# A change to a kernel

A Trainium2 kernel in Tile for eight cores. Each change is traced through the code before it is run; then its result is given, and at the end why.

## The inputs

From the reference program:

~~~python
D_MODEL = 1024
BATCH = 1
SEQ = 1024
DEPTH = 1
MEM_LEN = 256
SSM_WIDTH = D_MODEL // 2
SSM_GROUP = 16
SSM_GROUPS = SSM_WIDTH // SSM_GROUP
SSM_STATE = 64
SSM_LOG_STEP_MIN = math.log(1e-3)
SSM_LOG_STEP_MAX = math.log(1e-1)
GLA_WIDTH = D_MODEL - SSM_WIDTH
GLA_HEADS = 4
GLA_DV = GLA_WIDTH // GLA_HEADS
GLA_DK = GLA_DV // 2
GLA_KEY_WIDTH = GLA_HEADS * GLA_DK
GLA_GATE_RANK = 16
GLA_TAU = 16.0
GLA_CHUNK = 16
MIX_WIDTH = SSM_WIDTH + GLA_WIDTH
IN_COLS = SSM_WIDTH + 2 * GLA_KEY_WIDTH + 2 * GLA_WIDTH + GLA_GATE_RANK
MEM_HEADS = 4
MEM_HEAD_DIM = D_MODEL // MEM_HEADS
D_FF = 4 * D_MODEL
DN_ALPHA = (2.0 * DEPTH) ** 0.25
DN_BETA = (8.0 * DEPTH) ** -0.25
LN_EPS = 1e-5
kernel_name = "hybrid_s5_gla_memxattn_deepnorm"
~~~

The reference program's inputs, by name, type and shape, before any split over the cores:

~~~text
x: bfloat16 [1, 1024, 1024]
mem: bfloat16 [1, 256, 1024]
emb_ln_g: bfloat16 [1024]
emb_ln_b: bfloat16 [1024]
mem_ln_g: bfloat16 [1024]
mem_ln_b: bfloat16 [1024]
w_in: bfloat16 [1, 1024, 2064]
ssm_lam_re: bfloat16 [1, 32, 64]
ssm_lam_im: bfloat16 [1, 32, 64]
ssm_log_step: bfloat16 [1, 32]
ssm_b_re: bfloat16 [1, 32, 64, 16]
ssm_b_im: bfloat16 [1, 32, 64, 16]
ssm_c_re: bfloat16 [1, 32, 16, 64]
ssm_c_im: bfloat16 [1, 32, 16, 64]
ssm_d: bfloat16 [1, 32, 16]
w_glu: bfloat16 [1, 512, 512]
b_glu: bfloat16 [1, 512]
w_gate_up: bfloat16 [1, 16, 256]
b_gate: bfloat16 [1, 256]
gla_norm_g: bfloat16 [1, 512]
w_out: bfloat16 [1, 1024, 1024]
ln1_g: bfloat16 [1, 1024]
ln1_b: bfloat16 [1, 1024]
w_mq: bfloat16 [1, 1024, 1024]
w_mkv: bfloat16 [1, 1024, 2048]
w_mo: bfloat16 [1, 1024, 1024]
ln2_g: bfloat16 [1, 1024]
ln2_b: bfloat16 [1, 1024]
w_ff1: bfloat16 [1, 1024, 4096]
w_ff2: bfloat16 [1, 4096, 1024]
ln3_g: bfloat16 [1, 1024]
ln3_b: bfloat16 [1, 1024]
~~~

## The kernel

This version passes the check below.

~~~python
import math
import ml_dtypes
import numpy as np
import concourse.bass as bass
from concourse import mybir
F32 = mybir.dt.float32
BF16 = mybir.dt.bfloat16
F16 = mybir.dt.float16
U16 = mybir.dt.uint16
ACT = mybir.ActivationFunctionType
ALU = mybir.AluOpType
AX = mybir.AxisListType
ALPHA = 2.0 ** 0.25
EPS = 1e-5
GROUPS = [list(range(8))]
NM = 9 + 128
def input_shard_spec():
    every = ("core_a", "core_b", "hbm")
    grouped = {
        k: (None, every, None) for k in ("ssm_lam_re", "ssm_lam_im", "ssm_d")
    }
    grouped.update(
        {k: (None, every, None, None) for k in ("ssm_b_re", "ssm_b_im", "ssm_c_re", "ssm_c_im")}
    )
    return {
        "x": (None, every, None),
        "w_mkv": (None, None, every),
        "ssm_log_step": (None, every),
        **grouped,
    }
def bc(ap, axis, n):
    a = ap.unsqueeze(axis)
    shape = list(a.shape)
    shape[axis] = n
    return a.to_broadcast(shape)
def kernel(tc, ins, outs):
    nc = tc.nc
    out = outs[0]
    p = np.arange(128)
    ident_np = np.eye(128, dtype=np.float32)
    sel_np = np.zeros((128, 2, 2, 128), np.float32)
    sel_np[p, p // 64, 0, p % 64] = 1
    sel_np[p, p // 64, 1, 64 + p % 64] = 1
    sel_bf = sel_np.reshape(128, 512).astype(ml_dtypes.bfloat16)
    ident_bf = ident_np.astype(ml_dtypes.bfloat16)
    j, i = p[:, None], p[None, :]
    m0 = ((j // 16 == i // 16) & (j <= i)).astype(np.uint16)
    m1 = (j // 16 < i // 16).astype(np.uint16)
    tt, tp = p[None, :], p[:, None]
    def between(lo, hi):
        return ((tp > lo) & (tp <= hi)).astype(np.float32)
    dm = [between(tt // 16 * 16 + 7, tt) - between(tt, tt // 16 * 16 + 7)]
    for s_ in (64, 32, 16):
        rf_ = tt // (2 * s_) * (2 * s_) + s_ - 1
        dm.append(between(rf_, tt) + between(tt, rf_))
    dm += [between(tt * 0 - 1, tt), between(tt, tt * 0 + 127)]
    dm_np = np.concatenate(dm, 1).astype(ml_dtypes.bfloat16)
    cb_np = np.concatenate([ident_bf.view(np.uint16), m0, m1, sel_bf.view(np.uint16)], 1)
    mult = np.concatenate([np.arange(9), 8 * np.arange(128)]).astype(np.float32)
    mult_np = mult[None, :]
    pid_np = (7 - np.arange(8)[None, :] < np.arange(8)[:, None]).astype(np.float32)
    cb_d = nc.inline_tensor(cb_np, name="c_u16")
    mult_d = nc.inline_tensor(mult_np, name="c_mult")
    pid_d = nc.inline_tensor(pid_np, name="c_pid")
    dm_d = nc.inline_tensor(dm_np.view(np.uint16), name="c_dm")
    from contextlib import ExitStack
    with ExitStack() as es:
        cst = es.enter_context(tc.sbuf_pool(name="cst", bufs=1))
        wp = es.enter_context(tc.sbuf_pool(name="wp", bufs=1))
        big = es.enter_context(tc.sbuf_pool(name="big", bufs=5))
        wk = es.enter_context(tc.sbuf_pool(name="wk", bufs=1))
        sm = es.enter_context(tc.sbuf_pool(name="sm", bufs=2))
        ps = es.enter_context(tc.psum_pool(name="ps", bufs=1))
        es_a = ExitStack()
        wa = es_a.enter_context(tc.sbuf_pool(name="wa", bufs=1))
        def bank(dtype=F32, shape=(128, 512)):
            return ps.tile(list(shape), dtype, name="bank", tag="bank", bufs=4)
        def acc1(n, shape=(128, 512)):
            return ps.tile(list(shape), F32, name="acc%d" % n, tag="acc%d" % n, bufs=1)
        def trb(dt=BF16):
            return ps.tile([128, 8, 128], dt, name="trb", tag="trb", bufs=2)
        def after(later, first, sync=False):
            tc.add_manual_dep(later.ins, first.ins.name, mybir.DependencyInfo(
                mybir.DependencyClass.Sync if sync else mybir.DependencyClass.NoSync, mybir.DependencyReason.DATA),
                reason="order")
        zero = cst.tile([128, 512], BF16, name="zero")
        mhalf = cst.tile([128, 4], F32, name="mhalf")
        ones = cst.tile([128, 128], F32, name="ones")
        Sh = wa.tile([128, 2, 2, 132], BF16, name="Sh")
        nc.vector.memset(zero[:], 0.0)
        nc.vector.memset(mhalf[:], -0.5)
        nc.vector.memset(ones[:], 1.0)
        nc.vector.memset(Sh[:, :, :, 0:4], 0.0)
        dummy = cst.tile([128, 1], F32, name="dummy")
        V, G, A, PE = nc.vector, nc.gpsimd, nc.scalar, nc.tensor
        def table(func):
            A.activation(dummy[:], zero[:, 0:1], func)
        def warm(n, t=None):
            t = bank() if t is None else t
            for _ in range(n):
                PE.matmul(t[:], zero[:, 0:128], zero[:], start=True, stop=True)
        vecs = [("emb_ln_g", 8), ("emb_ln_b", 8), ("mem_ln_g", 8), ("mem_ln_b", 8), ("ln1_g", 8),
                ("ln1_b", 8), ("ln2_g", 8), ("ln2_b", 8), ("b_glu", 4), ("gla_norm_g", 4)]
        col, r0 = {}, 0
        prow0 = cst.tile([16, 128], BF16, name="prow0")
        prow1 = cst.tile([56, 128], BF16, name="prow1")
        pload = {}
        for n, (k, m) in enumerate(vecs):
            if n == 2:
                r0 = 32
            col[k] = r0
            src = ins[k]
            src = (src[:] if len(src.shape) == 1 else src[0]).rearrange("(a b) -> a b", b=128)
            pload[k] = ((prow0[r0:r0 + m, :] if n < 2 else prow1[r0 - 32:r0 - 32 + m, :]), src)
            r0 += m
        def load_vec(k, eng):
            return eng.dma_start(out=pload[k][0], in_=pload[k][1])
        x_sb = wa.tile([128, 1024], BF16, name="x_sb")
        lr_b = cst.tile([128, 2], BF16, name="lr_b")
        li_b = cst.tile([128, 2], BF16, name="li_b")
        ls_b = cst.tile([128, 4], BF16, name="ls_b")
        multb = cst.tile([128, NM], F32, name="multb")
        cb = cst.tile([128, 384], U16, name="cb")
        cbs = cst.tile([128, 512], U16, name="cbs")
        bb = cst.tile([128, 2, 2, 16], BF16, name="bb")
        cc0 = cst.tile([64, 2, 64], BF16, name="cc0")
        wgu = cst.tile([17, 256], BF16, name="wgu")
        dsk = cst.tile([128, 1], BF16, name="dsk")
        dmx = cst.tile([128, 6, 128], U16, name="dmx")
        dmat = dmx[:].rearrange("p a b -> p (a b)").bitcast(BF16)
        pidm = cst.tile([128, 8], F32, name="pidm")
        ident = cb[:, 0:128].bitcast(BF16)
        mk = cb[:, 128:384]
        sel = cbs[:].bitcast(BF16).rearrange("p (h a b) -> p h a b", h=2, a=2)
        st_v = "(q a) s -> (a s) q"
        A.dma_start(out=ls_b[:], in_=ins["ssm_log_step"][0:1, :].to_broadcast([128, 4]))
        A.dma_start(out=li_b[:], in_=ins["ssm_lam_im"][0].rearrange(st_v, a=2))
        A.dma_start(out=cb[:, 0:384], in_=cb_d[:, 0:384])
        A.dma_start(out=multb[:], in_=mult_d[0:1, :].to_broadcast([128, NM]))
        nc.sync.dma_start(out=x_sb[:], in_=ins["x"][0])
        nc.sync.dma_start(out=lr_b[:], in_=ins["ssm_lam_re"][0].rearrange(st_v, a=2))
        load_vec("emb_ln_g", nc.sync)
        load_vec("emb_ln_b", nc.sync)
        for ri, sfx in enumerate(("re", "im")):
            G.dma_start(out=bb[:, ri], in_=ins["ssm_b_" + sfx][0].rearrange("(q a) s h -> (a s) q h", a=2))
        w_in = ins["w_in"][0].rearrange("(k p) c -> p k c", p=128)
        win_a = big.tile([128, 8, 1024], BF16, name="win_a", tag="w")
        win_u, win_qk = win_a[:, :, 0:512], win_a[:, :, 512:1024]
        win_b = big.tile([128, 8, 1024], BF16, name="win_b", tag="w")
        win_v, win_r = win_b[:, :, 0:512], win_b[:, :, 512:1024]
        win_g = wp.tile([128, 8, 16], BF16, name="win_g")
        issued = []
        tiny = []
        def load(dst, src):
            d = nc.sync.dma_start(out=dst, in_=src)
            if len(issued) >= 4:
                tc.add_manual_dep(d.ins, issued[-4].ins.name, mybir.DependencyInfo(
                    mybir.DependencyClass.Sync, mybir.DependencyReason.DATA), reason="few loads in flight")
            issued.append(d)
            if tiny:
                tiny.pop(0)()
        def load2(dst, src, n=4):
            w = dst.shape[1] // n
            for h in range(n):
                load(dst[:, h * w:h * w + w], src[:, h * w:h * w + w])
        load2(win_u, w_in[:, :, 0:512], 2)
        for ri, sfx in enumerate(("re", "im")):
            nc.sync.dma_start(out=cc0[:, ri], in_=ins["ssm_c_" + sfx][0].rearrange("g h s -> (g h) s"))
        nc.sync.dma_start(out=win_g[:], in_=w_in[:, :, 2048:2064])
        nc.sync.dma_start(out=wgu[0:16, :], in_=ins["w_gate_up"][0])
        nc.sync.dma_start(out=wgu[16:17, :], in_=ins["b_gate"][0:1, :])
        load2(win_qk, w_in[:, :, 512:1024])
        nc.sync.dma_start(out=dmx[:].rearrange("p a b -> p (a b)"), in_=dm_d[:, :])
        for a in range(2):
            nc.sync.dma_start(out=dsk[a * 64:a * 64 + 64], in_=ins["ssm_d"][0].rearrange("g h -> (g h)").unsqueeze(1))
        tiny += [lambda k=k: load_vec(k, nc.sync) for k, _ in vecs[2:]]
        tiny.append(lambda: nc.sync.dma_start(out=cbs[:], in_=cb_d[:, 384:896]))
        load2(win_v, w_in[:, :, 1024:1536])
        load2(win_r, w_in[:, :, 1536:2048])
        mem_sb = wa.tile([128, 2, 1024], BF16, name="mem_sb")
        load2(mem_sb[:], ins["mem"][0].rearrange("(a p) d -> p a d", p=128), 2)
        wkv = wp.tile([128, 8, 256], BF16, name="wkv")
        load2(wkv[:], ins["w_mkv"][0].rearrange("(k p) c -> p k c", p=128), 2)
        wglu = wp.tile([128, 4, 512], BF16, name="wglu")
        load2(wglu[:], ins["w_glu"][0].rearrange("(k p) c -> p k c", p=128), 2)
        def load_big(src, name, pool=None):
            t = (pool or big).tile([128, 8, 1024], BF16, name=name, tag="w")
            load2(t, src, 8)
            return t
        kp = "(k p) c -> p k c"
        w_out = load_big(ins["w_out"][0].rearrange(kp, p=128), "w_out")
        w_mq = load_big(ins["w_mq"][0].rearrange(kp, p=128), "w_mq")
        w_mo = load_big(ins["w_mo"][0].rearrange(kp, p=128), "w_mo")
        ff1_d = ins["w_ff1"][0].rearrange(kp, p=128)
        ff2_d = ins["w_ff2"][0].rearrange(kp, p=128)
        g3 = cst.tile([128, 1024], BF16, name="g3")
        b3 = cst.tile([128, 1024], BF16, name="b3")
        nc.sync.dma_start(out=g3[0:1, :], in_=ins["ln3_g"][0:1])
        nc.sync.dma_start(out=b3[0:1, :], in_=ins["ln3_b"][0:1])
        def ln_stats(halves):
            st = sm.tile([128, 2, 6], F32, name="ln_st")
            for h in range(2):
                V.bn_stats(st[:, h], halves[h])
            mv = sm.tile([128, 2], F32, name="ln_mv")
            V.bn_aggr(mv[:], st[:].rearrange("p a b -> p (a b)"))
            return mv
        def rstd(dst, var, eps):
            V.tensor_scalar(var, var, eps, None, ALU.add)
            G.tensor_tensor(dst, var, mhalf[:, 0:1], ALU.pow)
        def ln_norm(halves, eps, after=None, dve=False):
            mv = ln_stats(halves)
            rs = sm.tile([128, 2], F32, name="ln_rs")
            rstd(rs[:, 0:1], mv[:, 1:2], eps)
            xh = sm.tile([128, 1024], F16, name="ln_xh")
            if dve:
                after()
                for h in range(2):
                    V.tensor_scalar(xh[:, h * 512:h * 512 + 512], halves[h], mv[:, 0:1], rs[:, 0:1], ALU.subtract, ALU.mult)
                return xh, None
            V.tensor_scalar(rs[:, 1:2], mv[:, 0:1], -1.0, None, ALU.mult)
            A.activation(xh[:, 512:1024], halves[1], ACT.Identity, bias=rs[:, 1:2])
            V.tensor_scalar(xh[:, 0:512], halves[0], mv[:, 0:1], None, ALU.subtract)
            dg = sm.tile([128, 128], F16, name="ln_dg")
            V.tensor_scalar(dg[:], idh[:], rs[:, 0:1], None, ALU.mult)
            return xh, dg[:]
        def to_T(xh, g, b, name, dst=None, split=(0, 2, 4, 6), mid=None):
            xh, dg = xh
            o = {}
            if dg is None:
                t = {e: trb(F16) for e in (True, False) if (split if e else len(split) < 8)}
                for k in range(8):
                    o[k] = t[k in split][:, k, :]
                    PE.transpose(o[k], xh[:, k * 128:(k + 1) * 128], idh[:])
            else:
                t = [ps.tile([128, 4, 128], F32, name="trb", tag="trb", bufs=2) for _ in range(2)]
                for k in range(8):
                    o[k] = t[k % 2][:, k // 2, :]
                    PE.matmul(o[k], xh[:, k * 128:(k + 1) * 128], dg, start=True, stop=True)
            if mid is not None:
                mid()
            h = dst if dst is not None else wk.tile([128, 8, 128], F16, name=name, tag={"h2T": "yT"}.get(name, name))[:]
            for k in range(8):
                gc = pcol[:, col[g] + k:col[g] + k + 1]
                bcl = pcol[:, col[b] + k:col[b] + k + 1]
                if k in split:
                    V.tensor_scalar(h[:, k, :], o[k], gc, bcl, ALU.mult, ALU.add)
                else:
                    A.activation(h[:, k, :], o[k], ACT.Identity, bias=bcl, scale=gc)
            return h
        uT = wk.tile([128, 8, 64], BF16, name="uT")
        kvg = wk.tile([128, 8, 512], F16, name="kvg")
        NU = 256 + 4
        stg = wk.tile([128, 8, NU], BF16, name="stg")
        gR = wk.tile([128, 8, 64], BF16, name="gR")
        NOUT = 4
        OW = 1024 // NOUT
        es1 = ExitStack()
        cc = es1.enter_context(tc.collective(replica_groups=GROUPS, sems=4,
                                             shared_outs=[uT[:], kvg[:], stg[:], gR[:]]))
        sems = cc.sems
        ms = ExitStack()
        ET = mybir.EngineType
        ms.enter_context(tc.manual_schedule(engines={ET.PE, ET.DVE, ET.Activation, ET.Pool, ET.SP}))
        glr = wa.tile([17, 128], F16, name="glr")
        G.memset(glr[:], 1.0)
        EXt = wa.tile([128, 2, 1216], BF16, name="EX")
        CXt = wa.tile([128, 2, 1216], BF16, name="CX")
        rho = wa.tile([128, 2, 2, 128], F32, name="rho")
        G.memset(EXt[:].bitcast(F32), 0.0)
        G.memset(rho[:], 0.0)
        warm(10)
        idh = cst.tile([128, 128], F16, name="idh")
        pcol = cst.tile([128, 96], F32, name="pcol")
        def small(name, shape=(128, 2)):
            return cst.tile(list(shape), F32, name=name)
        lr, li, stp, zr, th, tmp2, thr = (small(n) for n in ("lr", "li", "stp", "zr", "th", "tmp2", "thr"))
        den, t1, t2, nr, fr, fi = (small(n) for n in ("den", "t1", "t2", "nr", "fr", "fi"))
        ste = small("ste", (128, 4))
        MAGIC = 1.5 * 2.0 ** 23
        C1 = 6.28125
        C2 = 2 * math.pi - 6.28125
        mg = wa.tile([128, 2, 9], F32, name="mg")
        def s5_first():
            V.tensor_copy(idh[:], ident)
            V.tensor_copy(lr[:], lr_b[:])
            V.tensor_copy(li[:], li_b[:])
        def s5_scalars():
            A.activation(ste[:], ls_b[:], ACT.Exp)
            stv = ste[:].rearrange("p (q a) -> p q a", a=2)
            for a in range(2):
                V.tensor_copy(stp[a * 64:a * 64 + 64], stv[a * 64:a * 64 + 64, :, a])
            V.tensor_tensor(th[:], li[:], stp[:], ALU.mult)
            V.tensor_tensor(zr[:], lr[:], stp[:], ALU.mult)
            for q in range(2):
                A.activation(mg[:, q], multb[:, 0:9], ACT.Exp, scale=zr[:, q:q + 1])
        pt = bank(BF16, (128, 1024))
        PE.transpose(pt[:, 0:16], prow0[:], ident[0:16, 0:16])
        warm(2)
        xh = ln_norm([x_sb[:, 0:512], x_sb[:, 512:1024]], EPS, after=s5_first, dve=True)
        V.tensor_copy(pcol[:, 0:16], pt[:, 0:16])
        s5_scalars()
        hT = to_T(xh, "emb_ln_g", "emb_ln_b", "hT", split=(2, 6), mid=lambda: warm(4))
        table(ACT.Sin)
        V.tensor_scalar(tmp2[:], th[:], 1.0 / (2 * math.pi), MAGIC, ALU.mult, ALU.add)
        V.tensor_tensor(t1[:], lr[:], lr[:], ALU.mult)
        V.tensor_scalar(tmp2[:], tmp2[:], MAGIC, None, ALU.subtract)
        V.tensor_tensor(t2[:], li[:], li[:], ALU.mult)
        V.scalar_tensor_tensor(thr[:], tmp2[:], -C1, th[:], ALU.mult, ALU.add)
        V.tensor_tensor(den[:], t1[:], t2[:], ALU.add)
        V.scalar_tensor_tensor(thr[:], tmp2[:], -C2, thr[:], ALU.mult, ALU.add)
        V.reciprocal(den[:], den[:])
        V.tensor_scalar(thr[:], thr[:], 1.0 / (2 * math.pi), None, ALU.mult)
        for q in range(2):
            G.tensor_scalar(rho[:, q, :, 1:128], bc(ones[:, 0:127], 1, 2), mg[:, q, 8:9], None, ALU.mult)
        G.memset(CXt[:].bitcast(F32), 0.0)
        qx = wa.tile([128, 2, 2, 128], BF16, name="qx")
        G.memset(qx[:].bitcast(F32), 0.0)
        pid = nc.gpsimd.partition_id()
        G.dma_start(out=pidm[:], in_=pid_d[bass.ds(pid, 1), :].to_broadcast([128, 8]))
        ang = wa.tile([128, 2, 2, NM], F32, name="ang", tag="f2", bufs=5)
        angt = wa.tile([128, 2, 2, NM], F32, name="angt", tag="f2", bufs=5)
        for a in range(2):
            for q in range(2):
                V.tensor_scalar(ang[:, a, q], multb[:], thr[:, q:q + 1], 0.25 * a, ALU.mult, ALU.add)
        V.tensor_scalar(angt[:], ang[:], MAGIC, MAGIC, ALU.add, ALU.subtract)
        V.tensor_tensor(ang[:], ang[:], angt[:], ALU.subtract)
        sc_t = wa.tile([128, 2, 2, NM], F32, name="sc_t")
        pu = [bank(F32, (128, 2, 128)) for _ in range(2)]
        for n, k in enumerate((0, 1, 2, 3, 4, 5, 6, 7)):
            for m in range(4):
                PE.matmul(pu[m // 2][:, m % 2, :], win_u[:, k, m * 128:(m + 1) * 128], hT[:, k, :],
                          start=(n == 0 and m % 2 == 0), stop=(n == 7 and m % 2 == 1), skip_group_check=True)
        A.activation(sc_t[:], ang[:], ACT.Sin, scale=6.2831845)
        uS = wa.tile([128, 8, 64], BF16, name="uS")
        for mh in range(2):
            for par in range(2):
                for a in range(2):
                    src = pu[mh][a * 64:a * 64 + 64].rearrange("p m (t b) -> p m t b", b=2)[:, :, :, 1 - par]
                    dst = uS[par * 64:par * 64 + 64].rearrange("p (m a) t -> p m a t", a=2)[:, 2 * mh:2 * mh + 2, a, :]
                    (V.tensor_copy if mh else A.copy)(dst, src)
        cc.remote_dma_broadcast_einops(uT[:], uS[:], remote_sem=sems[0], rearrange="R p S f -> S p R f")
        cc.wait_inc(sems[0], 16, acquire=[uT[:]])
        pC = bank(BF16, (128, 1024))
        for ri in range(2):
            for g2 in range(2):
                PE.transpose(pC[g2 * 64:g2 * 64 + 64, ri * 64:ri * 64 + 64], cc0[:, ri, :], ident[0:64, 0:64])
        pg = bank(F32, (128, 512))
        for k in range(8):
            PE.matmul(pg[0:16, 0:128], win_g[:, k, :], hT[:, k, :], start=(k == 0), stop=(k == 7))
        Cs = wa.tile([128, 2, 2, 16], F32, name="Cs")
        Cn = wa.tile([128, 2, 2, 16], F32, name="Cn")
        pCv = pC[:, 0:128].rearrange("p (r q a h) -> p r q a h", r=2, q=2, a=2)
        def c_copy(g2):
            pr = slice(g2 * 64, g2 * 64 + 64)
            V.tensor_copy(Cs[pr], pCv[pr, :, :, g2, :])
        PW = wa.tile([128, 2, 2, 9], F32, name="PW")
        V.tensor_tensor(PW[:, 0], sc_t[:, 1, :, 0:9], mg[:], ALU.mult)
        V.tensor_tensor(PW[:, 1], sc_t[:, 0, :, 0:9], mg[:], ALU.mult)
        table(ACT.Softplus)
        ar, ai = PW[:, 0, :, 1], PW[:, 1, :, 1]
        V.tensor_scalar(nr[:], ar, 1.0, None, ALU.subtract)
        V.tensor_tensor(t2[:], ai, li[:], ALU.mult)
        V.tensor_copy(glr[0:16, :], pg[0:16, 0:128])
        V.tensor_tensor(t1[:], nr[:], lr[:], ALU.mult)
        V.tensor_tensor(zr[:], ai, lr[:], ALU.mult)
        c_copy(0)
        V.tensor_tensor(fr[:], t1[:], t2[:], ALU.add)
        V.tensor_tensor(th[:], nr[:], li[:], ALU.mult)
        c_copy(1)
        V.tensor_tensor(fr[:], fr[:], den[:], ALU.mult)
        G.tensor_scalar(Cn[:], Cs[:], -1.0, None, ALU.mult)
        V.tensor_tensor(fi[:], zr[:], th[:], ALU.subtract)
        Bd = wa.tile([128, 2, 2, 16], F32, name="Bd")
        tb = [wa.tile([128, 2, 16], F32, name="tb%d" % n) for n in range(4)]
        frb, fib = bc(fr[:], 2, 16), bc(fi[:], 2, 16)
        V.tensor_tensor(tb[0][:], bb[:, 0], frb, ALU.mult)
        V.tensor_tensor(fi[:], fi[:], den[:], ALU.mult)
        V.tensor_tensor(tb[2][:], bb[:, 1], frb, ALU.mult)
        V.tensor_tensor(tb[1][:], bb[:, 1], fib, ALU.mult)
        V.tensor_tensor(tb[3][:], bb[:, 0], fib, ALU.mult)
        V.tensor_tensor(Bd[:, 0], tb[0][:], tb[1][:], ALU.subtract)
        V.tensor_tensor(Bd[:, 1], tb[2][:], tb[3][:], ALU.add)
        kT = wa.tile([128, 2, 128], BF16, name="kT")
        def qk_half(n, hp, pq):
            c0 = n * 256 + hp * 128
            for k in range(8):
                PE.matmul(pq[:, hp, :], win_qk[:, k, c0:c0 + 128], hT[:, k, :], start=(k == 0), stop=(k == 7))
        pq = bank(F32, (128, 2, 128))
        qk_half(0, 0, pq)
        pG = bank(F32, (128, 512))
        PE.matmul(pG[:, 0:256], glr[:], wgu[:], start=True, stop=True)
        ga = wa.tile([128, 256], F32, name="ga")
        gk = wa.tile([128, 256], F32, name="gk")
        gkh = wa.tile([128, 2, 256], BF16, name="gkh")
        A.activation(ga[:], pG[:, 0:256], ACT.Softplus, scale=-1.0)
        table(ACT.Exp)
        qk_half(0, 1, pq)
        for h2 in range(2):
            sl = slice(h2 * 64, h2 * 64 + 64)
            A.activation(qx[sl, :, h2, :], pq[sl], ACT.Copy, scale=64.0 ** -0.5)
        pq = bank(F32, (128, 2, 128))
        for hp in range(2):
            qk_half(1, hp, pq)
        A.copy(kT[:], pq[:])
        ff1 = [load_big(ff1_d[:, :, 0:1024], "ff1_0")]
        EX, CX = (t[:, :, 0:1152].rearrange("p r (q k c) -> p r q k c", q=2, c=64) for t in (EXt, CXt))
        w1, w2, w3, w4 = (wa.tile([128, 2, 9, 16], F32, name="w%d" % n) for n in range(1, 5))
        def spread(V, w1, w2, dst, ri, s0, nk, a_r, a_i, x0, x1, op, parts=(0, 1)):
            if 0 in parts:
                V.tensor_tensor(w1[:, :, 0:nk], bc(a_r, 3, 16), bc(x0, 2, nk), ALU.mult)
                V.tensor_tensor(w2[:, :, 0:nk], bc(a_i, 3, 16), bc(x1, 2, nk), ALU.mult)
            if 1 not in parts:
                return
            for g2 in range(2):
                pr = slice(g2 * 64, g2 * 64 + 64)
                dv = dst[pr, ri].rearrange("p (q f) -> p q f", q=2)[:, :, s0 * 64:(s0 + nk) * 64]
                dv = dv.rearrange("p q (k c) -> p q k c", c=64)[:, :, :, g2 * 16:g2 * 16 + 16]
                V.tensor_tensor(dv, w1[pr, :, 0:nk], w2[pr, :, 0:nk], op)
        er, ei = PW[:, 0, :, 0:8], PW[:, 1, :, 0:8]
        dd = cst.tile([128, 2, 64], BF16, name="dd")
        for par in range(2):
            G.tensor_scalar(dd[:, par], ident[:, 64 - 64 * par:128 - 64 * par], dsk[:], None, ALU.mult)
        spread(G, w3, w4, CXt, 1, 0, 9, PW[:, 0], PW[:, 1], Cn[:, 1], Cn[:, 0], ALU.add)
        Fq = wa.tile([128, 5, 2, 2, 128], BF16, name="Fq")
        Fk = wa.tile([128, 5, 2, 128], BF16, name="Fk")
        sc = wa.tile([128, 4, 128], BF16, name="sc")
        G.memset(Fq[:, 3].bitcast(F32), 0.0)
        G.memset(Fk[:, 3].bitcast(F32), 0.0)
        cx0 = (CXt, 0, 0, 9, PW[:, 0], PW[:, 1], Cs[:, 0], Cs[:, 1], ALU.subtract)
        spread(G, w3, w4, *cx0)
        spread(V, w1, w2, EXt, 0, 1, 8, er, ei, Bd[:, 0], Bd[:, 1], ALU.subtract)
        WX = wk.tile([128, 2, 4, 2, 128], BF16, name="WX", tag="A8")
        def wx_half(ri, copy):
            t = trb()
            for n in range(8):
                i2, q = n // 2, n % 2
                PE.transpose(t[:, n, :], EX[:, ri, q, 1 + 2 * i2:3 + 2 * i2, :].rearrange("p k c -> p (k c)"), ident)
            copy(WX[:, ri].rearrange("p a b d -> p (a b) d"), t[:])
        wx_half(0, A.copy)
        V.tensor_scalar(gk[:], ga[:], -1.0 / 16, -10.0, ALU.mult, ALU.max)
        V.tensor_copy(gkh[:, 0], gk[:])
        V.tensor_tensor(gkh[:, 1], gk[:], gkh[:, 0], ALU.subtract)
        E = wa.tile([128, 7, 2, 128], BF16, name="E")
        stS = wk.tile([128, NU], BF16, name="stS")
        pB = bank(F32, (128, 2, 2, 128))
        for hp in range(2):
            for n in range(2):
                PE.matmul(pB[:, hp].rearrange("p a b -> p (a b)"), gkh[:, n, hp * 128:hp * 128 + 128], dmat[:, 512:768],
                          start=(n == 0), stop=(n == 1))
        A.activation(E[:, 5:7].rearrange("p a h b -> p h a b"), pB[:], ACT.Exp)
        dB = wa.tile([128, 2], F32, name="dB")
        A.activation(dB[:], pB[:, :, 0, 127], ACT.Exp)
        pv = bank()
        v = wa.tile([128, 4, 128], BF16, name="v")
        def v_part(ks):
            for k in ks:
                PE.matmul(pv[:], hT[:, k, :], win_v[:, k, :], start=(k == 0), stop=(k == 7))
        v_part(range(4))
        spread(V, w1, w2, EXt, 1, 1, 8, er, ei, Bd[:, 1], Bd[:, 0], ALU.add)
        V.tensor_tensor(Fk[:, 4], kT[:], E[:, 6], ALU.mult)
        wx_half(1, A.copy)
        tk = trb()
        for hp in range(2):
            PE.transpose(tk[:, hp, :], Fk[:, 4, hp, :], ident)
        khat = wa.tile([128, 2, 128], BF16, name="khat")
        V.tensor_copy(khat[:], tk[:, 0:2, :])
        V.tensor_copy(stS[:, 256:258], dB[:])
        V.tensor_tensor(stS[:, 258:260], dB[:], stS[:, 256:258], ALU.subtract)
        uj = uT[:].rearrange("p r (c i) -> p i (r c)", i=4)
        cosT = sc_t[:, 1, :, 9:NM]
        sinT = sc_t[:, 0, :, 9:NM]
        z1 = wa.tile([128, 2, 2, 128], F32, name="z1", tag="f2", bufs=5)
        z2 = wa.tile([128, 2, 2, 128], F32, name="z2", tag="f2", bufs=5)
        Z = wa.tile([128, 2, 2, 128], F32, name="Z", tag="f2", bufs=5)
        Sg = wa.tile([128, 2, 2, 128], F32, name="Sg", tag="f2", bufs=5)
        fl = "p a b c -> p (a b c)"
        def px_half(ri):
            pX = bank(F32, (128, 2, 128))
            for q in range(2):
                for i2 in range(4):
                    PE.matmul(pX[:, q, :], WX[:, ri, i2, q, :], uj[:, 3 - i2, :], start=(i2 == 0), stop=(i2 == 3))
            return pX
        pX = px_half(0)
        V.tensor_tensor(z1[:, :, 0], pX[:], cosT, ALU.mult)
        V.tensor_tensor(z2[:, :, 0], pX[:], sinT, ALU.mult)
        v_part(range(4, 8))
        A.copy(v[:].rearrange("p a b -> p (a b)"), pv[:])
        pX = px_half(1)
        V.tensor_tensor(z2[:, :, 1], pX[:], sinT, ALU.mult)
        V.tensor_tensor(z1[:, :, 1], pX[:], cosT, ALU.mult)
        pU = bank(F32, (128, 2, 128))
        for h in range(4):
            hq, o = h // 2, (h % 2) * 64
            PE.matmul(pU[o:o + 64, hq, :], khat[:, hq, o:o + 64], v[:, h, :], start=True, stop=True)
        A.copy(stS[:, 0:256].rearrange("p (a b) -> p a b", a=2), pU[:])
        cc.remote_dma_broadcast_einops(stg[:], stS[:], remote_sem=sems[1], repeat="R p f -> S p R f")
        cc.wait_inc(sems[1], 16, acquire=[stg[:]])
        npid = wk.tile([128, 8], F32, name="npid")
        G.tensor_scalar(npid[:], pidm[:], -1.0, 1.0, ALU.mult, ALU.add)
        wone = wk.tile([128, 2, 8], F32, name="wone")
        G.memset(wone[:], 0.0)
        G.memset(wone[:, :, 0:1], 1.0)
        G.memset(sc[:], 0.0)
        for hp in range(2):
            pD = bank(F32, (128, 4, 128))
            for n in range(2):
                PE.matmul(pD[:].rearrange("p a b -> p (a b)"), gkh[:, n, hp * 128:hp * 128 + 128], dmat[:, 0:512],
                          start=(n == 0), stop=(n == 1))
            A.activation(E[:, 0, hp], pD[:, 0], ACT.Exp)
            A.activation(E[:, 1, hp], pD[:, 0], ACT.Exp, scale=-1.0)
            A.activation(E[:, 2:5, hp], pD[:, 1:4], ACT.Exp)
        pK = bank(F32, (128, 4, 2, 64))
        for dl in range(4):
            for par in range(2):
                for n in range(4):
                    ri, q = n // 2, n % 2
                    PE.matmul(pK[:, dl, par, :], EX[:, ri, q, 2 * dl + par:2 * dl + par + 2, :].rearrange("p k c -> p (k c)"),
                              CX[:, ri, q, 0, :], start=(n == 0), stop=(n == 3 and dl > 0))
                if dl == 0:
                    PE.matmul(pK[:, 0, par, :], ident, dd[:, par], start=False, stop=True)
        KD = wa.tile([128, 4, 128], BF16, name="KD")
        A.copy(KD[:].rearrange("p a b -> p (a b)"), pK[:].rearrange("p a b c -> p (a b c)"))
        msum = wk.tile([128, 2], F32, name="msum")
        mmv = wk.tile([128, 2, 2], F32, name="mmv")
        mrs = wk.tile([128, 2], F32, name="mrs")
        mxh = [sm.tile([128, 1024], F16, name="ln_xh") for _ in range(2)]
        A.activation(mxh[0][:], mem_sb[:, 0], ACT.Copy, accum_out=msum[:, 0:1])
        A.activation(mxh[0][:], mem_sb[:, 0], ACT.Square, accum_out=msum[:, 1:2])
        pr_ = bank()
        for k in range(8):
            PE.matmul(pr_[:], hT[:, k, :], win_r[:, k, :], start=(k == 0), stop=(k == 7))
        r_sb = wa.tile([128, 512], F32, name="r_sb", tag="x_sb")
        A.copy(r_sb[:], pr_[:])
        table(ACT.Gelu_apprx_tanh)
        ff1.append(load_big(ff1_d[:, :, 1024:2048], "ff1_1"))
        pt = bank(BF16, (128, 1024))
        PE.transpose(pt[:, 0:56], prow1[:], ident[0:56, 0:56])
        G.tensor_tensor(Fq[:, 0], qx[:], bc(E[:, 0], 2, 2), ALU.mult)
        G.tensor_tensor(Fk[:, 0], kT[:], E[:, 1], ALU.mult)
        for n, s in enumerate((64, 32, 16)):
            cv = "p a (c t) -> p a c t"
            for hp in range(2):
                qv = Fq[:, 1 + n, hp].rearrange(cv, t=2 * s)[:, :, :, s:2 * s]
                xv = qx[:, hp].rearrange(cv, t=2 * s)[:, :, :, s:2 * s]
                ev = bc(E[:, 2 + n, hp].rearrange("p (c t) -> p c t", t=2 * s)[:, :, s:2 * s], 1, 2)
                G.tensor_tensor(qv, xv, ev, ALU.mult)
            def left(t):
                return t.rearrange(cv, t=2 * s)[:, :, :, 0:s]
            G.tensor_tensor(left(Fk[:, 1 + n]), left(kT[:]), left(E[:, 2 + n]), ALU.mult)
        V.tensor_tensor(Z[:, :, 0], z1[:, :, 0], z2[:, :, 1], ALU.add)
        V.tensor_tensor(Z[:, :, 1], z1[:, :, 1], z2[:, :, 0], ALU.subtract)
        V.tensor_tensor_scan(Sg[:].rearrange(fl), rho[:].rearrange(fl), Z[:].rearrange(fl), 0.0, ALU.mult, ALU.add)
        py = acc1(1, (128, 4, 128))
        for dl in range(4):
            PE.matmul(py[:, dl:4, :], KD[:, dl, :], uj[:, 0:4 - dl, :], start=(dl == 0), stop=False,
                      skip_group_check=True)
        V.tensor_tensor(Fq[:, 4], qx[:], bc(E[:, 5], 2, 2), ALU.mult)
        A.copy(pcol[:, 32:88], pt[:, 0:56])
        dall = wk.tile([128, 2, 8], F32, name="dall")
        wcum = wk.tile([128, 2, 8], F32, name="wcum")
        V.memset(dall[:, :, 0:1], 0.0)
        V.tensor_tensor(z1[:], Sg[:], bc(cosT, 2, 2), ALU.mult)
        V.tensor_tensor(z2[:], Sg[:], bc(sinT, 2, 2), ALU.mult)
        for a in range(2):
            V.tensor_tensor(dall[:, a, 1:8], stg[:, 7:0:-1, 256 + a], stg[:, 7:0:-1, 258 + a], ALU.add)
        V.tensor_tensor(Sh[:, :, 0, 4:132], z1[:, :, 0], z2[:, :, 1], ALU.subtract)
        V.tensor_tensor(dall[:, :, 1:8], dall[:, :, 1:8], bc(npid[:, 0:7], 1, 2), ALU.max)
        V.tensor_tensor(Sh[:, :, 1, 4:132], z1[:, :, 1], z2[:, :, 0], ALU.add)
        V.tensor_tensor_scan(wcum[:].rearrange("p a b -> p (a b)"), dall[:].rearrange("p a b -> p (a b)"),
                             wone[:].rearrange("p a b -> p (a b)"), 0.0, ALU.mult, ALU.add)
        V.tensor_scalar(mmv[:, 0], msum[:], 1.0 / 1024, None, ALU.mult)
        V.tensor_tensor(wcum[:], wcum[:], bc(pidm[:], 1, 2), ALU.mult)
        V.tensor_tensor(mrs[:, 0:1], mmv[:, 0, 0:1], mmv[:, 0, 0:1], ALU.mult)
        for m in range(4):
            for n in range(4):
                ri, q = n // 2, n % 2
                PE.matmul(py[:, m, :], CX[:, ri, q, 2 * m + 1:2 * m + 3, :].rearrange("p k c -> p (k c)"),
                          Sh[:, q, ri, 3:131], start=False, stop=(n == 3), skip_group_check=True)
        gS = wa.tile([128, 8, 64], BF16, name="gS")
        A.activation(gS[:].rearrange("p s (c j) -> p j (s c)", j=4), py[:], ACT.Gelu_apprx_tanh)
        cc.remote_dma_broadcast_einops(gR[:], gS[:], remote_sem=sems[2], rearrange="R p S f -> S p R f")
        cc.wait_inc(sems[2], 16, acquire=[gR[:]])
        p0 = bank(F32, (128, 4, 128))
        for hp in range(2):
            hs = slice(2 * hp, 2 * hp + 2)
            PE.matmul(p0[:, hs, :], Fk[:, 0, hp, :], Fq[:, 0, hp], start=True, stop=True)
        p1 = bank(F32, (128, 4, 128))
        PE.matmul(p1[:].rearrange("p a b -> p (a b)"), zero[:, 0:128], Fq[:, 0].rearrange("p a b c -> p (a b c)"),
                  start=True, stop=False, skip_group_check=True)
        for hp in range(2):
            hs = slice(2 * hp, 2 * hp + 2)
            PE.matmul(p1[0:64, hs, 64:128], Fk[:, 1, hp, 0:64], Fq[:, 1, hp, :, 64:128], start=False, stop=True,
                      skip_group_check=True)
        for hp in range(2):
            hs = slice(2 * hp, 2 * hp + 2)
            for c in range(2):
                a = 64 * c
                PE.matmul(p1[a:a + 32, hs, a + 32:a + 64], Fk[:, 2, hp, a:a + 32], Fq[:, 2, hp, :, a + 32:a + 64],
                          start=False, stop=True, skip_group_check=True)
            for c in range(4):
                a = 32 * c
                PE.matmul(p1[a:a + 32, hs, a:a + 32], Fk[:, 3, hp, a:a + 32], Fq[:, 3, hp, :, a:a + 32],
                          start=False, stop=True, skip_group_check=True)
        us = wk.tile([128, 7, 256], BF16, name="us", tag="A8")
        for hp in range(2):
            for b in range(7):
                src, dst, w = stg[:, b, hp * 128:hp * 128 + 128], us[:, b, hp * 128:hp * 128 + 128], wcum[:, hp, 7 - b:8 - b]
                if b >= 5:
                    A.activation(dst, src, ACT.Copy, scale=w)
                else:
                    V.tensor_scalar(dst, src, w, None, ALU.mult)
        V.tensor_tensor(mmv[:, 0, 1:2], mmv[:, 0, 1:2], mrs[:, 0:1], ALU.subtract)
        V.copy_predicated(sc[:], bc(mk[:, 0:128], 1, 4), p0[:])
        V.tensor_scalar(mmv[:, 0, 1:2], mmv[:, 0, 1:2], 0.0, EPS, ALU.max, ALU.add)
        V.copy_predicated(sc[:], bc(mk[:, 128:256], 1, 4), p1[:])
        bgh = wk.tile([128, 4], F32, name="bgh")
        V.tensor_scalar(bgh[:], pcol[:, col["b_glu"]:col["b_glu"] + 4], 0.5, None, ALU.mult)
        gn = cst.tile([128, 4], F32, name="gn")
        V.tensor_scalar(gn[:], pcol[:, col["gla_norm_g"]:col["gla_norm_g"] + 4], 0.5 / ALPHA, None, ALU.mult)
        table(ACT.Exp)
        rt = wa.tile([128, 512], F32, name="rt", tag="f2", bufs=5)
        sr = wa.tile([128, 4, 128], F32, name="sr", tag="f2", bufs=5)
        mst = sm.tile([128, 2, 6], F32, name="ln_st")
        for h in range(2):
            V.bn_stats(mst[:, h], mem_sb[:, 1, h * 512:h * 512 + 512])
        V.bn_aggr(mmv[:, 1], mst[:].rearrange("p a b -> p (a b)"))
        po = bank(F32, (128, 4, 128))
        for h in range(4):
            hp = h // 2
            for b in range(7):
                PE.matmul(po[:, h, :], Fq[:, 4, hp, h % 2], us[:, b, hp * 128:(hp + 1) * 128],
                          start=(b == 0 and h == 0), stop=False, skip_group_check=True)
        for h in range(4):
            PE.matmul(po[:, h, :], sc[:, h, :], v[:, h, :], start=False, stop=True, skip_group_check=True)
        pgt = bank(F32, (128, 4, 128))
        for m in range(4):
            dst = pgt[:, m, :].rearrange("p (t a) -> p a t", a=2)
            for jh in range(2):
                for par in range(2):
                    PE.matmul(dst[:, jh], sel[:, jh, par, :], gR[:, 2 * m + par, :], start=(par == 0), stop=(par == 1))
        gT = wa.tile([128, 4, 128], BF16, name="gT", tag="gkh")
        gth = wa.tile([128, 4, 128], F32, name="gth", tag="f2", bufs=5)
        yT = wk.tile([128, 8, 128], F16, name="yT")
        ssq = sm.tile([128, 4], F32, name="ssq")
        rso = sm.tile([128, 4], F32, name="rso")
        junk = wa.tile([128, 128], F32, name="junk")
        for h in range(4):
            A.activation(junk[:], po[:, h, :], ACT.Square, accum_out=ssq[:, h:h + 1])
        A.activation(rt[:], r_sb[:], ACT.Tanh, scale=0.5)
        V.tensor_scalar(mmv[:, 1, 1:2], mmv[:, 1, 1:2], EPS, None, ALU.add)
        V.tensor_copy(gT[:], pgt[:])
        V.tensor_scalar(rso[:], ssq[:], 1.0 / 128, EPS, ALU.mult, ALU.add)
        G.tensor_tensor(rso[:], rso[:], mhalf[:], ALU.pow)
        G.tensor_tensor(mrs[:], mmv[:, :, 1], mhalf[:, 0:2], ALU.pow)
        G.tensor_scalar(mxh[0][:], mem_sb[:, 0], mmv[:, 0, 0:1], mrs[:, 0:1], ALU.subtract, ALU.mult)
        pgl = bank(F32, (128, 4, 128))
        for m in range(4):
            for k in range(4):
                PE.matmul(pgl[:, m, :], wglu[:, k, m * 128:(m + 1) * 128], gT[:, k, :], start=(k == 0), stop=(k == 3))
        V.scalar_tensor_tensor(sr[:].rearrange("p a b -> p (a b)"), rt[:], 1.0, r_sb[:], ALU.add, ALU.mult)
        pgs = wa.tile([128, 4, 128], F32, name="pgs", tag="f2", bufs=5)
        A.activation(pgs[:], pgt[:], ACT.Copy, scale=0.5 / ALPHA)
        for m in range(4):
            A.activation(gth[:, m, :], pgl[:, m, :], ACT.Tanh, bias=bgh[:, m:m + 1], scale=0.5)
        nb1 = wk.tile([128, 1], F32, name="nb1")
        o2 = wa.tile([128, 4, 128], BF16, name="o2", tag="gk")
        for h in range(4):
            V.scalar_tensor_tensor(o2[:, h, :], po[:, h, :], rso[:, h:h + 1], sr[:, h, :], ALU.mult, ALU.mult)
        V.tensor_scalar(nb1[:], mmv[:, 1, 0:1], mrs[:, 1:2], -1.0, ALU.mult, ALU.mult)
        A.activation(mxh[1][:], mem_sb[:, 1], ACT.Identity, bias=nb1[:], scale=mrs[:, 1:2])
        V.scalar_tensor_tensor(yT[:, 0:4], gth[:], 1.0, pgs[:], ALU.add, ALU.mult)
        def res_start(resT, n=0):
            a = [acc1(hf) for hf in range(2)]
            warm(n, a[0])
            for hf in range(2):
                for r in range(4):
                    PE.matmul(a[hf][:, r * 128:r * 128 + 128], resT[:, hf * 4 + r, :], ident, start=(r == 0),
                              stop=False, skip_group_check=True)
            return a
        y1a = res_start(hT, 2)
        to = trb()
        for h in range(4):
            PE.transpose(to[:, h, :], o2[:, h, :], ident)
        for h in range(4):
            V.tensor_scalar(yT[:, 4 + h, :], to[:, h, :], gn[:, h:h + 1], None, ALU.mult)
        mT = wk.tile([128, 8, 256], F16, name="mT", tag="mT")
        def project(a, actT, w_of, nk, late=4, mid={}):
            ks = list(range(nk))
            order = [(k, hf) for k in ks[:-late] for hf in range(2)]
            order += [(k, hf) for hf in range(2) for k in ks[-late:]]
            for n, (k, hf) in enumerate(order):
                if n in mid:
                    mid[n]()
                PE.matmul(a[hf][:], actT[:, k, :], w_of(k)[:, hf * 512:hf * 512 + 512], start=False,
                          stop=(k == ks[-1]), skip_group_check=True)
            return [a[0][:], a[1][:]]
        es_a.close()
        big2 = es.enter_context(tc.sbuf_pool(name="big2", bufs=3, reuse_waits="tile"))
        for a in (2, 3):
            ff1.append(load_big(ff1_d[:, :, a * 1024:(a + 1) * 1024], "ff1_%d" % a, big2))
        ff2 = [load_big(ff2_d[:, a * 8:(a + 1) * 8, :], "ff2_%d" % a, big2 if a == 0 else None) for a in range(4)]
        mem_T = lambda a, split: to_T((mxh[a], None), "mem_ln_g", "mem_ln_b", None,
                                      dst=mT[:, :, a * 128:a * 128 + 128], split=split)
        y1 = project(y1a, yT, lambda k: w_out[:, k, :], 8, mid={4: lambda: mem_T(1, (0, 2, 4, 6)), 8: lambda: mem_T(0, (0, 2, 4, 6))})
        kvS = wk.tile([128, 512], F16, name="kvS")
        pkv = bank(F32, (128, 2, 256))
        def mem_kv(a):
            for m in range(2):
                for k in range(8):
                    PE.matmul(pkv[:, m, a * 128:a * 128 + 128], wkv[:, k, m * 128:(m + 1) * 128],
                              mT[:, k, a * 128:a * 128 + 128], start=(k == 0), stop=(k == 7))
        onesb = cst.tile([1, 128], BF16, name="onesb")
        V.memset(onesb[:], 1.0)
        def rows_out(dst):
            t = [bank(), bank()]
            for hf in range(2):
                PE.matmul(t[hf][:], onesb[:], dst[0:1, hf * 512:hf * 512 + 512], start=True, stop=True)
            return t
        def rows_in(dst, t):
            for hf in range(2):
                (V.tensor_copy if hf else A.copy)(dst[:, hf * 512:hf * 512 + 512], t[hf][:])
        mem_kv(1)
        mem_kv(0)
        rows = []
        xh1 = ln_norm(y1, EPS / ALPHA ** 2)
        A.copy(kvS[:], pkv[:].rearrange("p a b -> p (a b)"))
        cc.remote_dma_broadcast_einops(kvg[:], kvS[:], remote_sem=sems[3], repeat="R p f -> S p R f")
        cc.wait_inc(sems[3], 16, acquire=[kvg[:]])
        h1T = to_T(xh1, "ln1_g", "ln1_b", "h1T", mid=lambda: rows.extend(rows_out(g3)))
        mqT = wk.tile([128, 8, 128], F16, name="mqT")
        pT = wk.tile([128, 4, 2, 128], F16, name="pT", tag="pT")
        oT = wk.tile([128, 8, 128], F16, name="oT", tag="hT")
        vm = wk.tile([128, 2, 1024], F16, name="vm", tag="mT")
        isc = 256.0 ** -0.5
        pqs, pss, pes = [], [], []
        def mq(g):
            pq = bank(F32, (128, 4, 128))
            for k in range(8):
                for m in range(4):
                    c0 = (g * 4 + m) * 128
                    PE.matmul(pq[:, m, :], w_mq[:, k, c0:c0 + 128], h1T[:, k, :], start=(k == 0 and m == 0),
                              stop=(k == 7 and m == 3), skip_group_check=True)
            A.copy(mqT[:, 4 * g:4 * g + 4], pq[:])
        def scores(g):
            t = bank(F32, (128, 2, 256))
            for h2 in range(2):
                h = g * 2 + h2
                for m in range(2):
                    PE.matmul(t[:, h2, :], mqT[:, 2 * h + m, :], kvg[:, h, m * 256:(m + 1) * 256],
                              start=(m == 0), stop=(m == 1))
            mx = sm.tile([128, 2], F32, name="mx")
            V.tensor_reduce(mx[:], t[:], AX.X, ALU.max)
            V.tensor_scalar(mx[:], mx[:], -isc, None, ALU.mult)
            pe = sm.tile([128, 2, 256], F16, name="pe")
            sums = sm.tile([128, 2], F32, name="sums")
            for h2 in range(2):
                A.activation(pe[:, h2], t[:, h2], ACT.Exp, bias=mx[:, h2:h2 + 1], scale=isc,
                             accum_out=sums[:, h2:h2 + 1])
            return pe, sums
        def norm(g, pe, sums):
            V.reciprocal(sums[:], sums[:])
            for h2 in range(2):
                V.tensor_scalar(pe[:, h2], pe[:, h2], sums[:, h2:h2 + 1], None, ALU.mult)
        def probs(g, pe, sums):
            t = bank(F16, (128, 4, 128))
            for n in range(4):
                PE.transpose(t[:, n, :], pe[:, n // 2, (n % 2) * 128:(n % 2) * 128 + 128], idh[:])
            (V.tensor_copy if g else A.copy)(pT[:, 2 * g:2 * g + 2].rearrange("p a b c -> p (a b) c"), t[:, 0:4])
        def av(g):
            pov = bank(F32, (128, 4, 128))
            for n in range(4):
                h, m = 2 * g + n // 2, n % 2
                for mt in range(2):
                    c0 = h * 256 + m * 128
                    PE.matmul(pov[:, n, :], vm[:, mt, c0:c0 + 128], pT[:, h, mt, :], start=(mt == 0), stop=(mt == 1))
            A.activation(oT[:, 4 * g:4 * g + 4], pov[:], ACT.Copy, scale=1.0 / ALPHA)
        mq(0)
        mq(1)
        s0 = scores(0)
        s1 = scores(1)
        for mt in range(2):
            t = trb(F16)
            for n in range(8):
                r, m = 4 + n // 2, n % 2
                PE.transpose(t[:, n, :], kvg[:, r, m * 256 + mt * 128:m * 256 + mt * 128 + 128], idh[:])
            (V.tensor_copy if mt else A.copy)(vm[:, mt], t[:].rearrange("p a b -> p (a b)"))
        y2a = res_start(h1T, 3)
        norm(0, *s0)
        norm(1, *s1)
        probs(0, *s0)
        probs(1, *s1)
        av(0)
        av(1)
        rows_in(g3, rows)
        y2 = project(y2a, oT, lambda k: w_mo[:, k, :], 8)
        rows = rows_out(b3)
        warm(5)
        h2T = to_T(ln_norm(y2, EPS / ALPHA ** 2), "ln2_g", "ln2_b", "h2T")
        rows_in(b3, rows)
        hid = wk.tile([128, 32, 128], BF16, name="hid", tag="A8")
        for g in range(8):
            pf = bank(F32, (128, 4, 128))
            for k in range(8):
                for m in range(4):
                    f = g * 4 + m
                    PE.matmul(pf[:, m, :], ff1[f // 8][:, k, (f % 8) * 128:(f % 8) * 128 + 128], h2T[:, k, :],
                              start=(k == 0 and m == 0), stop=(k == 7 and m == 3), skip_group_check=True)
            rl = sm.tile([128, 4, 128], BF16, name="rl")
            A.activation(rl[:], pf[:], ACT.Relu, scale=ALPHA ** -0.5)
            V.tensor_tensor(hid[:, g * 4:g * 4 + 4], rl[:], rl[:], ALU.mult)
        y3 = project(res_start(h2T), hid, lambda k: ff2[k // 8][:, k % 8, :], 32, late=8)
        ms.close()
        es1.close()
        ogt = big.tile([128, NOUT, 8, OW], BF16, name="ogt", tag="w")
        with tc.collective(replica_groups=GROUPS, sems=NOUT, shared_outs=[ogt[:]]) as cc2:
            mv = ln_stats(y3)
            rs = sm.tile([128, 2], F32, name="ln_rs")
            rstd(rs[:, 0:1], mv[:, 1:2], EPS / ALPHA ** 2)
            xg = wk.tile([128, 1024], F32, name="xg", tag="mT")
            cols = [slice(n * OW, (n + 1) * OW) for n in range(NOUT)]
            src = [y3[n * OW // 512][:, n * OW % 512:n * OW % 512 + OW] for n in range(NOUT)]
            fo = wk.tile([128, NOUT, OW], BF16, name="fo", tag="pT")
            def scaled(n):
                V.scalar_tensor_tensor(xg[:, cols[n]], src[n], mv[:, 0:1], g3[:, cols[n]], ALU.subtract, ALU.mult)
            def send(n):
                V.scalar_tensor_tensor(fo[:, n], xg[:, cols[n]], rs[:, 0:1], b3[:, cols[n]], ALU.mult, ALU.add)
                cc2.remote_dma_broadcast_einops(ogt[:, n], fo[:, n], remote_sem=cc2.sems[n], repeat="R p f -> S p R f")
                cc2.wait_inc(cc2.sems[n], 16, acquire=[ogt[:, n]])
                nc.sync.dma_start(out=out[0].rearrange("(r p) f -> p r f", r=8)[:, :, cols[n]], in_=ogt[:, n])
            scaled(0)
            send(0)
            for n in range(1, NOUT):
                scaled(n)
                send(n)
~~~

## The check

Each version is built for the chip and then run in the instruction-level simulator with its race detector on. The run must end, and the outputs must be finite and agree with the reference within bounds. A version can fail by a data race, a semaphore race, a deadlock, NaN or inf, wrong values, a read of memory that it has not written, or a refusal by the build. The simulator fills memory that was never written with NaN and refuses most reads of bytes that still belong to an earlier tile. Tile gives a tile its slot at its first write; tiles of one tag take their slots in the order in which the code first writes them, while other ready work may be reordered; a deadlock over slots is found when the kernel is built.

## Change 1, to the kernel above

~~~diff
--- before.py
+++ after.py
@@ -698,7 +698,13 @@
         big2 = es.enter_context(tc.sbuf_pool(name="big2", bufs=3, reuse_waits="tile"))
         for a in (2, 3):
             ff1.append(load_big(ff1_d[:, :, a * 1024:(a + 1) * 1024], "ff1_%d" % a, big2))
-        ff2 = [load_big(ff2_d[:, a * 8:(a + 1) * 8, :], "ff2_%d" % a, big2 if a == 0 else None) for a in range(4)]
+        ff2 = [load_big(ff2_d[:, a * 8:(a + 1) * 8, :], "ff2_%d" % a, big2 if a == 0 else None) for a in range(2)]
+        ff2 += [big.tile([128, 8, 1024], BF16, name="ff2_%d" % a, tag="w") for a in (2, 3)]
+        for hf in range(2):
+            cs = slice(hf * 512, hf * 512 + 512)
+            for a in (2, 3):
+                for n in range(4):
+                    load(ff2[a][:, 2 * n:2 * n + 2, cs], ff2_d[:, a * 8 + 2 * n:a * 8 + 2 * n + 2, cs])
         mem_T = lambda a, split: to_T((mxh[a], None), "mem_ln_g", "mem_ln_b", None,
                                       dst=mT[:, :, a * 128:a * 128 + 128], split=split)
         y1 = project(y1a, yT, lambda k: w_out[:, k, :], 8, mid={4: lambda: mem_T(1, (0, 2, 4, 6)), 8: lambda: mem_T(0, (0, 2, 4, 6))})
@@ -808,27 +814,50 @@
             rl = sm.tile([128, 4, 128], BF16, name="rl")
             A.activation(rl[:], pf[:], ACT.Relu, scale=ALPHA ** -0.5)
             V.tensor_tensor(hid[:, g * 4:g * 4 + 4], rl[:], rl[:], ALU.mult)
-        y3 = project(res_start(h2T), hid, lambda k: ff2[k // 8][:, k % 8, :], 32, late=8)
+        y3 = project(res_start(h2T), hid, lambda k: ff2[k // 8][:, k % 8, :], 32, late=16)
         ms.close()
         es1.close()
-        ogt = big.tile([128, NOUT, 8, OW], BF16, name="ogt", tag="w")
-        with tc.collective(replica_groups=GROUPS, sems=NOUT, shared_outs=[ogt[:]]) as cc2:
+        rg = big.tile([128, 8, 512], BF16, name="rg", tag="w")
+        ogt = big.tile([128, 8192], BF16, name="ogt", tag="w")
+        o0 = ogt[:, 0:4096].rearrange("p (r f) -> p r f", r=8)
+        o1 = ogt[:, 4096:8192].rearrange("p (n r f) -> p n r f", n=2, r=8)
+        sg = wk.tile([128, 8, 8], F32, name="sg")
+        with tc.collective(replica_groups=GROUPS, sems=4, shared_outs=[rg[:], o1, sg[:]]) as cc2:
+            yr = wk.tile([128, 512], BF16, name="yr", tag="kvS")
+            c = A.copy(yr[:], y3[0])
+            after(c, issued[-4], sync=True)
+            cc2.remote_dma_broadcast_einops(rg[:], yr[:], remote_sem=cc2.sems[0], repeat="R p f -> S p R f")
             mv = ln_stats(y3)
-            rs = sm.tile([128, 2], F32, name="ln_rs")
+            rs = wk.tile([128, 8], F32, name="rs8")
+            V.memset(rs[:], 0.0)
             rstd(rs[:, 0:1], mv[:, 1:2], EPS / ALPHA ** 2)
-            xg = wk.tile([128, 1024], F32, name="xg", tag="mT")
-            cols = [slice(n * OW, (n + 1) * OW) for n in range(NOUT)]
-            src = [y3[n * OW // 512][:, n * OW % 512:n * OW % 512 + OW] for n in range(NOUT)]
-            fo = wk.tile([128, NOUT, OW], BF16, name="fo", tag="pT")
-            def scaled(n):
-                V.scalar_tensor_tensor(xg[:, cols[n]], src[n], mv[:, 0:1], g3[:, cols[n]], ALU.subtract, ALU.mult)
-            def send(n):
-                V.scalar_tensor_tensor(fo[:, n], xg[:, cols[n]], rs[:, 0:1], b3[:, cols[n]], ALU.mult, ALU.add)
-                cc2.remote_dma_broadcast_einops(ogt[:, n], fo[:, n], remote_sem=cc2.sems[n], repeat="R p f -> S p R f")
-                cc2.wait_inc(cc2.sems[n], 16, acquire=[ogt[:, n]])
-                nc.sync.dma_start(out=out[0].rearrange("(r p) f -> p r f", r=8)[:, :, cols[n]], in_=ogt[:, n])
-            scaled(0)
-            send(0)
-            for n in range(1, NOUT):
-                scaled(n)
-                send(n)
+            xg = wk.tile([128, 512], F32, name="xg", tag="mT")
+            fo = wk.tile([128, 2, 256], BF16, name="fo", tag="pT")
+            for n in range(2):
+                cs = slice(n * 256, n * 256 + 256)
+                V.scalar_tensor_tensor(xg[:, cs], y3[1][:, cs], mv[:, 0:1], g3[:, 512 + n * 256:768 + n * 256],
+                                       ALU.subtract, ALU.mult)
+            V.tensor_scalar(rs[:, 1:2], mv[:, 0:1], rs[:, 0:1], -1.0, ALU.mult, ALU.mult)
+            cc2.remote_dma_broadcast_einops(sg[:], rs[:], remote_sem=cc2.sems[1], repeat="R p f -> S p R f")
+            od = out[0].rearrange("(r p) f -> p r f", r=8)
+            for n in range(2):
+                cs = slice(n * 256, n * 256 + 256)
+                V.scalar_tensor_tensor(fo[:, n], xg[:, cs], rs[:, 0:1], b3[:, 512 + n * 256:768 + n * 256],
+                                       ALU.mult, ALU.add)
+                cc2.remote_dma_broadcast_einops(o1[:, n], fo[:, n], remote_sem=cc2.sems[2 + n], repeat="R p f -> S p R f")
+            cc2.wait_inc(cc2.sems[0], 16, acquire=[rg[:]])
+            cc2.wait_inc(cc2.sems[1], 16, acquire=[sg[:]])
+            for n in range(2):
+                cc2.wait_inc(cc2.sems[2 + n], 16, acquire=[o1[:, n]])
+                nc.sync.dma_start(out=od[:, :, 512 + n * 256:768 + n * 256], in_=o1[:, n])
+            tn = wk.tile([128, 8, 512], F16, name="tn", tag="A8")
+            for r2 in range(4):
+                for r in (2 * r2, 2 * r2 + 1):
+                    if r2 == 0:
+                        V.tensor_scalar(tn[:, r], rg[:, r], sg[:, r, 0:1], sg[:, r, 1:2], ALU.mult, ALU.add)
+                    else:
+                        A.activation(tn[:, r], rg[:, r], ACT.Identity, bias=sg[:, r, 1:2], scale=sg[:, r, 0:1])
+                rr = slice(2 * r2, 2 * r2 + 2)
+                V.tensor_tensor(o0[:, rr], tn[:, rr], bc(g3[:, 0:512], 1, 2), ALU.mult)
+                V.tensor_tensor(o0[:, rr], o0[:, rr], bc(b3[:, 0:512], 1, 2), ALU.add)
+                nc.sync.dma_start(out=od[:, rr, 0:512], in_=o0[:, rr])
~~~

### Trace

1. Hunks in order.
   - ff2 loads: ff2_0 (pool `big2`) and ff2_1 (pool `big`, tag "w") load as before. ff2_2 and ff2_3 become bare `big` tiles, loaded in 16 pieces, columns 0:512 first.
   - `project`: `late=8` becomes 16, on banks acc0 and acc1.
   - Tail buffers: `rg` and `ogt` on tag "w", `sg` in wk, and `yr` on tag "kvS". `rs8` is new, `xg` and `fo` are halved, and `tn` goes on tag "A8".
   - Tail protocol: four semaphores as before. They now carry raw half 0, the statistics, and the two quarters of half 1.
   - Receiver: it normalises half 0 from `rg` and `sg` into `o0`, then stores.

2. Do the new loads cover ff2_2 and ff2_3? Trip hf=0, a=2, n=0 writes `ff2[2][:, 0:2, 0:512]` from ff2_d rows 16:18. Trip hf=0, a=3, n=3 writes k 6:8 from rows 30:32. Trip hf=1, a=3, n=3 writes the same rows, columns 512:1024. That is 2 halves x 2 tiles x 4 pieces = 16 loads. Every byte is written once, so coverage is complete.

3. Can the interleaving close a slot cycle? Tag "w" has five slots: win_a, win_b, w_out, w_mq, w_mo. ff1_0 and ff1_1 take the first two. First writes then run ff2_1, ff2_2, ff2_3, rg, ogt, which is the code order. The second-half loads of ff2_2 now sit behind ff2_3's first load, which may wait for w_mo's last reader, the y2 projection. That projection reads oT and w_mo, and no ff2. The ff2_2 and ff2_3 tiles are read only in the y3 projection. The four-back chain `issued[-4]` always points backwards. No cycle forms.

4. `late=16` with 32 values of k: the order is k=0..15 with both halves (32 matmuls), then hf=0 for k=16..31, then hf=1 for k=16..31. Each half meets each k once. `stop` falls on k=31, which is last for each half. `res_start` opens both banks with `start=(r == 0)`. Sums are unchanged. acc0 finishes while acc1 is still accumulating, and these are different banks.

5. `c = A.copy(yr[:], y3[0])` and `V.bn_stats` both read acc0. Could ScalarE and VectorE collide there? The Trainium skill says even two reads of one bank and quadrant by different engines collide. Tile, however, orders same-bank accesses of two engines within a tensor. Both name the acc0 tile, so they are serialised. VectorE's later `xg` reads are on acc1, after the PE's last write through the data dependency.

6. `after(c, issued[-4], sync=True)`: the helper is the function defined near the top, since the `after` in `ln_norm` is only a parameter. The last four issued loads are a=3, hf=1, n=0..3, so the copy waits for n=0. That load waits only for earlier loads and slots, none of which depends on the copy.

7. Slots and sizes in bytes per partition.
   - `rg` is 8*512*2 = 8192 and `ogt` is 16384, both within the 16384 slot. They take slots of finished weights, ff1_0 and ff1_1.
   - `yr` is 1024, equal to kvS. `xg` is 2048 in mT's 4096. `fo` is 1024 in pT's 2048. `tn` is 8*512*2 = 8192, equal to hid.
   - kvS was a remote send's source, so could `yr` overwrite it too early? `yr` is written after `es1.close()`, and Tile's release depends on all accessors, that send included.

8. Space, rounding tiles up to 32 bytes: cst 12800, wp 8448, big 81920. wk was 38880 and grows by sg 256 and rs8 32 to 39168. sm is 2 x 4608 = 9216. These total 151552.
   - wa comes to about 60672: EX and CX 9728, f2 5 x 2208, w1 to w4 4608, Fq 5120, Fk 2560, E 3584, mem_sb 4096, and the rest smaller.
   - The peak while wa is live is 212224. The Trainium skill puts the usable size at about 208 KiB, or 212992. About 768 bytes remain after the added 288. Later, big2's 49152 is smaller than wa. It fits, narrowly.

9. Is all of `rs` written before the stats send? `V.memset(rs[:], 0.0)` fills 8 columns, `rstd` writes column 0, and the `V.tensor_scalar` writes column 1 as mean * rstd * -1. Tile orders the GpSimd `pow` between the VectorE instructions. Each row sent is 32 bytes and lands in `sg[p, R, 0:8]`, 8 x 8 fp32, which matches "R p f -> S p R f".

10. Semaphores: sems[0] carries rg, sems[1] sg, sems[2] and sems[3] the two quarters. Each gets one broadcast and one wait for 16, the same value per broadcast as in the removed `send`. Could one wait be met by another transfer's increments? No semaphore is shared. All four sends precede the waits, so no core withholds a send a peer needs.

11. Remote writes into local buffers: `shared_outs=[rg[:], o1, sg[:]]` names every remote target. `o0` is ogt elements 0:4096 and is written only by local VectorE. `o1` is 4096:8192 and is written only by peers. The byte ranges are disjoint. The handling of a partial tile in `shared_outs` is not printed. Each read follows an acquire: `rg[:]` and `sg[:]` before the receiver loop, `o1[:, n]` before its store.

12. Receiver trips.
    - r2=0: VectorE makes tn[:, 0] and tn[:, 1] as rg * sg[:, r, 0] + sg[:, r, 1]. That is (y - mean) * rstd with the sender's statistics.
    - r2=1 and r2=3: ScalarE does the same with `scale` and `bias` pointers for r=2,3 and r=6,7.
    - `bc(g3[:, 0:512], 1, 2)` is [128, 2, 512], equal to `o0[:, rr]`. g3 and b3 hold all 128 partitions after `rows_in`. Operands are SBUF and start at partition 0; fp32 pointer scalars are legal.

13. Output mapping: half 1's quarter n uses g3 and b3 columns 512+256n to 768+256n and goes to the same output columns. Half 0 goes to 0:512. Eight ranks x 128 rows x 1024 columns are written once each. `o0[:, rr]` is stored after its add through a Tile dependency.

14. Do the new roundings cost too much? Half 0 is rounded to bf16 before normalisation, to fp16 in tn, and twice more to bf16 in the product and sum. Each bf16 rounding is about 2^-9 relative, and the passing output is bf16 already. The mean and rstd stay fp32. The error rises to perhaps two or three times a bf16 rounding. The bound is not printed, so this is a small residual risk.

15. Weighing: no fault was found. The riskiest new access is the remote write into `rg`, in a slot that held ff1_0. `shared_outs=[rg[:], o1, sg[:]]` and `cc2.wait_inc(cc2.sems[0], 16, acquire=[rg[:]])` close it. The remaining doubts are the narrow space margin, the partial tile `o1` in `shared_outs`, and the extra roundings. The forecast is that this version passes.

Verdict before the run: it passes the check (chance of passing: 77 in 100).

### Result

The version passed the check.

## Why change 1 passed

A near version read memory that it had not written, or went out of bounds:

~~~text
concourse.bass_interp.WorkerFailure: Worker process crashed during simulation: 1 (exit code 1), 6 (exit code 1), 8 (exit code 1)
Worker 1 raised RuntimeError: Attempt to read data for sbuf tensor rs8_1708 (id: 177) accessed memory that's partially uninitialized
(The other workers' errors are in this exception's `raised`, and on stderr.)
~~~

From that version to this one:

~~~diff
--- before.py
+++ after.py
@@ -830,4 +830,5 @@
             mv = ln_stats(y3)
             rs = wk.tile([128, 8], F32, name="rs8")
+            V.memset(rs[:], 0.0)
             rstd(rs[:, 0:1], mv[:, 1:2], EPS / ALPHA ** 2)
             xg = wk.tile([128, 512], F32, name="xg", tag="mT")
~~~

The near version broke at the statistics send. `cc2.remote_dma_broadcast_einops(sg[:], rs[:], ...)` reads all eight columns of `rs`, but the calculation writes only two: `rstd(rs[:, 0:1], ...)` writes column 0 and the later `V.tensor_scalar(rs[:, 1:2], ...)` writes column 1. `V.memset(rs[:], 0.0)` writes all eight first, so the source is whole when it is read.

The near version differs by that line alone. Its message, "Attempt to read data for sbuf tensor rs8_1708 ... partially uninitialized", names this tile. The unwritten part is columns 2 to 7. The message does not name the reading instruction, but the printed code leaves only the broadcast: every other read of `rs` takes `rs[:, 0:1]`, which `rstd` has written. The deciding rule is the check's own: no read of memory that the version has not written.

The receiver uses only `sg[:, r, 0:1]` and `sg[:, r, 1:2]`, so on a chip the other six columns would feed no result (not run). The exchange itself holds because each transfer has its own semaphore, gaining 2 from each of eight senders, 16 in all. The local reads of `rg`, `sg` and `o1` stand behind their `acquire=` lists.

The trace in hindsight. The forecast was right, by the real cause: step 9 asked whether all of `rs` is written before the send and closed it with `V.memset(rs[:], 0.0)`. Step 15 nevertheless named `rg` as the riskiest access.

Step 11 is false in saying `o1` is "written only by peers": 16 counts at 2 per sender make eight senders, so each core's own broadcast writes its slice too. The ranges stay disjoint.

The sums of step 8 recount to 151552, 60672 and 212224. The pass settles, for the check, the three doubts left open: the space margin, the partial tile in `shared_outs`, and the roundings. Step 11 said the handling of a partial tile is not printed; step 14's error size was an estimate.

To carry over. When a change sends a small statistics tile whole, compare the columns the send reads with the columns written before it, even if the receiver uses only a few.
